# A change to a kernel

A Trainium2 kernel in Tile. Each change is traced through the code before it is run; then its result is given, and at the end why.

## The inputs

From the reference program:

~~~python
D_MODEL = 1024
BATCH = 1
SEQ = 512
DEPTH = 4
N_MIXERS = 3
N_MLA_LAYERS = (DEPTH + 2) // 3
N_SWA_LAYERS = (DEPTH + 1) // 3
N_FOX_LAYERS = DEPTH // 3
BLOCK = 128
NEG_INF = -1e30
RMS_EPS = 1e-6
LN_EPS = 1e-5
DEEPNORM_ALPHA = (2 * DEPTH) ** 0.25
DEEPNORM_BETA = (8 * DEPTH) ** -0.25
MLA_HEADS = 16
MLA_NOPE_DIM = 64
MLA_ROPE_DIM = 32
MLA_V_DIM = 64
MLA_Q_RANK = 384
MLA_KV_RANK = 256
ROPE_THETA = 10000.0
MLA_WIDTH = MLA_HEADS * MLA_V_DIM
MLA_IN = MLA_Q_RANK + MLA_KV_RANK + MLA_ROPE_DIM + MLA_WIDTH
SWA_Q_HEADS = 16
SWA_KV_HEADS = 4
SWA_GROUP = SWA_Q_HEADS // SWA_KV_HEADS
SWA_HEAD_DIM = 64
WINDOW = 128
SWA_WIDTH = SWA_Q_HEADS * SWA_HEAD_DIM
SWA_KV_WIDTH = SWA_KV_HEADS * SWA_HEAD_DIM
SWA_IN = 2 * SWA_WIDTH + 2 * SWA_KV_WIDTH
FOX_HEADS = 16
FOX_HEAD_DIM = 64
FOX_WIDTH = FOX_HEADS * FOX_HEAD_DIM
FOX_IN = 4 * FOX_WIDTH + FOX_HEADS
kernel_name = "hybrid_mla_swa_fox_deepnorm"
_drawn_inputs = setup_inputs
def setup_inputs(seed: int = 0) -> dict:
    key = jax.random.key(seed)
    ks = jax.random.split(key, 16)
    def nrm(k, shape, scale):
        return jax.random.normal(k, shape, jnp.float32) * scale
    return {
        "x": nrm(ks[0], (BATCH, SEQ, D_MODEL), 1.0),
        "ln_g": 1.0 + nrm(ks[1], (DEPTH, D_MODEL), 0.02),
        "ln_b": nrm(ks[2], (DEPTH, D_MODEL), 0.02),
        "mla_w_in": nrm(ks[3], (N_MLA_LAYERS, D_MODEL, MLA_IN), D_MODEL ** -0.5),
        "mla_q_norm": 1.0 + nrm(ks[4], (N_MLA_LAYERS, MLA_Q_RANK), 0.02),
        "mla_w_q_up": nrm(ks[5], (N_MLA_LAYERS, MLA_Q_RANK, MLA_HEADS * (MLA_NOPE_DIM + MLA_ROPE_DIM)), MLA_Q_RANK ** -0.5),
        "mla_kv_norm": 1.0 + nrm(ks[6], (N_MLA_LAYERS, MLA_KV_RANK), 0.02),
        "mla_w_kv_up": nrm(ks[7], (N_MLA_LAYERS, MLA_KV_RANK, MLA_HEADS * (MLA_NOPE_DIM + MLA_V_DIM)), MLA_KV_RANK ** -0.5),
        "mla_w_out": nrm(ks[8], (N_MLA_LAYERS, MLA_WIDTH, D_MODEL), DEEPNORM_BETA * MLA_WIDTH ** -0.5),
        "swa_w_in": nrm(ks[9], (N_SWA_LAYERS, D_MODEL, SWA_IN), D_MODEL ** -0.5),
        "swa_sinks": nrm(ks[10], (N_SWA_LAYERS, SWA_Q_HEADS), 0.5),
        "swa_w_out": nrm(ks[11], (N_SWA_LAYERS, SWA_WIDTH, D_MODEL), DEEPNORM_BETA * SWA_WIDTH ** -0.5),
        "fox_w_in": nrm(ks[12], (N_FOX_LAYERS, D_MODEL, FOX_IN), D_MODEL ** -0.5),
        "fox_b_f": jax.random.uniform(ks[13], (N_FOX_LAYERS, FOX_HEADS), jnp.float32, 1.0, 4.0),
        "fox_w_out": nrm(ks[14], (N_FOX_LAYERS, FOX_WIDTH, D_MODEL), DEEPNORM_BETA * FOX_WIDTH ** -0.5),
    }
def setup_inputs(seed=0):
    import zlib
    import numpy as np
    out = dict(_drawn_inputs(seed))
    spreads = {}
    factors = {'mla_q_norm': 8.0, 'mla_kv_norm': 8.0, 'swa_sinks': 8.0, 'fox_b_f': 2.877}
    for name, (base, spread) in spreads.items():
        noise = np.random.default_rng([zlib.crc32(name.encode()), seed]).standard_normal(out[name].shape)
        drawn = base * np.exp(spread * noise) if base else spread * noise
        out[name] = jnp.asarray(drawn.astype(out[name].dtype))
    for name, factor in factors.items():
        out[name] = (out[name] * factor).astype(out[name].dtype)
    return out
~~~

## The kernel

This version passes the check below.

~~~python
import math
from contextlib import ExitStack
from itertools import chain, islice
import numpy as np
import concourse.bass as bass
import concourse.tile as tile
from concourse import mybir
from concourse._compat import with_exitstack
from concourse.masks import make_identity
F32 = mybir.dt.float32
F32R = mybir.dt.float32r
AF = mybir.ActivationFunctionType
ALU = mybir.AluOpType
PSUM = bass.MemoryType.PSUM
DRAM = bass.MemoryType.DRAM
D = 1024
S = 512
NT = S // 128
DEPTH = 4
H = 16
NP = H // 2
ALPHA = float((2 * DEPTH) ** 0.25)
LN_EPS = 1e-5
RMS_EPS = 1e-6
QR, KR = 384, 256
NEG = 1e30
DVE_LO = "OT"
SUB = 1024
T_ORDER = (((0, 0), (0, 1)), ((1, 0), (1, 1)), ((0, 2), (1, 2)), ((2, 0), (2, 1)), ((0, 3), (1, 3)), ((2, 2), (2, 3)))
FOX_FIRST = (("K", 0), ("Q", 0), ("G", 0), ("K", 1), ("Q", 1), ("G", 1))
FOX_REST = (("Q", 2), ("K", 2), ("V", 1), ("Q", 3), ("K", 3), ("G", 2), ("Q", 4), ("K", 4), ("V", 2), ("G", 3), ("Q", 5), ("K", 5),
            ("G", 4), ("Q", 6), ("K", 6), ("G", 5), ("V", 3), ("Q", 7), ("K", 7), ("G", 6), ("G", 7))
def layer_units(kind):
    u = []
    if kind == 0:
        for t in range(3):
            u += [("T", t, 0, SUB), ("T", t, 1, SUB)]
        def V(qd):
            return [("V", qd, 0, 512)]
        u += [("G", 0, 0, SUB), ("G", 1, 0, SUB), ("QK", 0, 0, SUB)] + V(0)
        for p in range(NP - 1):
            u.append(("QK", p + 1, 0, SUB))
            if p % 2:
                u += V((p + 1) // 2)
            if p + 2 < NP:
                u.append(("G", p + 2, 0, SUB))
    elif kind == 1:
        u += [("V", 0, 0, SUB), ("V", 0, 1, SUB), ("K", 0, 0, SUB), ("K", 1, 0, SUB), ("Q", 0, 0, SUB), ("G", 0, 0, SUB),
              ("Q", 1, 0, SUB)]
        for p in range(NP - 1):
            u.append(("G", p + 1, 0, SUB))
            if p + 2 < NP:
                u.append(("Q", p + 2, 0, SUB))
    else:
        u += [("V", 0, 0, SUB), ("V", 0, 1, SUB), ("F", 0, 0, SUB)]
        for n, a in FOX_FIRST + FOX_REST:
            u += [(n, a, 0, SUB), (n, a, 1, SUB)] if n == "V" else [(n, a, 0, SUB)]
    for t in range(2):
        u += [("O", t, s, SUB) for s in range(4)]
    return u
def all_units():
    out = []
    off = 0
    for layer in range(DEPTH):
        for (n, a, b, c) in layer_units(layer % 3):
            out.append(((layer, n, a, b), off, c))
            off += 128 * c
    return out, off
def pack_weights(inp):
    units, total = all_units()
    flat = np.zeros((total,), np.float32)
    def kblk(w, lo=0, hi=None):
        k = w.shape[0] // 128
        return w.reshape(k, 128, w.shape[1])[lo:hi].transpose(1, 0, 2).reshape(128, -1)
    for (layer, n, a, b), off, c in units:
        kind, j = layer % 3, layer // 3
        if kind == 0:
            w_in, w_out = inp["mla_w_in"][j], inp["mla_w_out"][j]
            if n == "T":
                ro = QR + KR
                kr = w_in[:, ro:ro + 32]
                ks = np.concatenate([kr[:, 16:], kr[:, :16]], 1)
                w = np.concatenate([w_in[:, :ro], kr, kr, ks, ks], 1)[:, a * 256:(a + 1) * 256]
                v = kblk(w, 4 * b, 4 * b + 4)
            elif n == "QK":
                wq = inp["mla_w_q_up"][j]
                wk = inp["mla_w_kv_up"][j].reshape(KR, H, 128)[:, 2 * a:2 * a + 2, :64].reshape(KR, 128)
                parts = []
                for h in (2 * a, 2 * a + 1):
                    wh = wq[:, h * 96:(h + 1) * 96]
                    nope, r1, r2 = wh[:, :64], wh[:, 64:80], wh[:, 80:96]
                    cols = [nope, r1, r2, r2, r1] if h % 2 == 0 else [r1, r2, r2, r1, nope]
                    parts.append(kblk(np.concatenate(cols, 1)))
                v = np.concatenate(parts + [kblk(wk)], 1)
            elif n == "V":
                wv = inp["mla_w_kv_up"][j].reshape(KR, H, 128)[:, 4 * a:4 * a + 4, 64:].reshape(KR, 256)
                v = kblk(wv)
            elif n == "G":
                g0 = QR + KR + 32
                v = kblk(w_in[:, g0 + a * 128:g0 + (a + 1) * 128])
        elif kind == 1:
            w_in, w_out = inp["swa_w_in"][j], inp["swa_w_out"][j]
            if n == "V":
                v = kblk(w_in[:, 1280:1536], 4 * b, 4 * b + 4)
            elif n in ("K", "Q", "G"):
                g0 = {"Q": 0, "K": 1024, "G": 1536}[n]
                v = kblk(w_in[:, g0 + a * 128:g0 + (a + 1) * 128])
        else:
            w_in, w_out = inp["fox_w_in"][j], inp["fox_w_out"][j]
            if n == "V":
                v = kblk(w_in[:, 2048 + a * 256:2048 + (a + 1) * 256], 4 * b, 4 * b + 4)
            elif n in ("K", "Q", "G", "F"):
                g0 = {"Q": 0, "K": 1024, "F": 3072, "G": 3088}[n]
                v = kblk(w_in[:, g0 + a * 128:g0 + (a + 1) * 128])
        if n == "O":
            v = kblk(w_out[:, a * 512:(a + 1) * 512], 2 * b, 2 * b + 2)
        flat[off:off + 128 * c] = v.reshape(-1)
    return flat
def shape_consts():
    mask = np.zeros((128, S), np.float32)
    r = np.arange(128)
    mask[:, S - 128:] = np.where(r[None, :] <= r[:, None], 0.0, NEG)
    inv = (np.float32(10000.0) ** (-np.arange(0, 32, 2, dtype=np.float32) / np.float32(32))).astype(np.float32)
    ang = np.arange(S, dtype=np.float32)[:, None] * inv[None, :]
    cos, sin = np.cos(ang).astype(np.float32), np.sin(ang).astype(np.float32)
    c0 = -(96.0 ** -0.5)
    rope = np.concatenate([cos.T, cos.T, -sin.T, sin.T], 0) * c0
    nope = np.full((64, S), c0)
    cs = np.stack([np.concatenate([nope, rope], 0), np.concatenate([rope, nope], 0)], 1).astype(np.float32)
    cc = np.concatenate([cos] * 4, 1)
    ss = np.concatenate([-sin, sin] * 2, 1)
    krt = np.stack([cc, ss], 1).reshape(NT, 128, 2, 64).transpose(1, 0, 2, 3).astype(np.float32)
    slopes = 2.0 ** (-8.0 * np.arange(1, H + 1, dtype=np.float32) / H)
    dist = (r[:, None] + 128 - np.arange(256)[None, :]).astype(np.float32)
    ok = (dist >= 0) & (dist < 128)
    ali = np.where(ok[None], slopes[:, None, None].astype(np.float32) * dist[None], NEG).astype(np.float32)
    return {
        "mask": mask,
        "cs": np.ascontiguousarray(cs),
        "krt": np.ascontiguousarray(krt),
        "alibi": np.ascontiguousarray(ali.transpose(1, 0, 2)),
    }
class Net:
    def __init__(self, ctx, tc, t):
        self.tc, self.nc, self.t = tc, tc.nc, t
        nc = self.nc
        pool = lambda name, bufs, **k: ctx.enter_context(tc.tile_pool(name=name, bufs=bufs, **k))
        self.const = pool("const", 1)
        self.p_xT = pool("xT", 1)
        self.p_vo = pool("vo", 5)
        self.p_wr = pool("wr", 3)
        self.p_wh = pool("wh", 8)
        self.p_qk = pool("qk", 2)
        self.p_kk = pool("kk", 4)
        self.p_pt = pool("pt", 3)
        self.p_p = pool("p", 2)
        self.p_g = pool("g", 4)
        self.p_o = pool("o", 2)
        self.p_hc = pool("hc", 1)
        self.p_cq = pool("cq", 1)
        self.p_s = pool("s", 6)
        self.p_st = pool("st", 2)
        self.ps_p = pool("ps_p", 3, space=PSUM)
        self.ps_s = pool("ps_s", 2, space=PSUM)
        self.ps_t = pool("ps_t", 2, space=PSUM)
        self.ps_o = pool("ps_o", 1, space=PSUM)
        self.dram = pool("dr", 1, space=DRAM)
        units, _ = all_units()
        self.units = units
        self.index = {u[0]: i for i, u in enumerate(units)}
        self.split_done = 0
        self.raw_done = 0
        self.raw, self.wh = {}, {}
        self.n = 0
        self.layer = 0
        self.tail_of = 0
        self.hold = len(units)
        self.pending = []
        self.x_dram = self.dram.tile([NT, 128, D], F32, tag="xd", name="xd")
        self.c_dram = self.dram.tile([H, S], F32, tag="cd", name="cd")
        self.ident = self.const.tile([128, 128], F32, tag="ident", name="ident")
        make_identity(nc, self.ident)
        self.half = self.const.tile([128, 8], F32, tag="half", name="half")
        nc.vector.memset(self.half[:], -0.5)
    def nm(self, s):
        self.n += 1
        return f"{s}_{self.n}"
    def load_consts(self):
        nc, t = self.nc, self.t
        self.mask = self.const.tile([128, S], F32, tag="mask", name="mask")
        nc.sync.dma_start(self.mask[:], t["mask"])
        self.cs = self.const.tile([128, 2, S], F32, tag="cs", name="cs")
        nc.sync.dma_start(self.cs[:], t["cs"])
        self.gain = self.const.tile([128, 2, 5], F32, tag="gain", name="gain")
        nc.sync.dma_start(self.gain[:], t["gain"])
        self.sink = self.const.tile([128, H], F32, tag="sink", name="sink")
        nc.sync.dma_start(self.sink[:], t["sinks"][0:1, :].to_broadcast([128, H]))
        self.nsink = self.const.tile([128, H], F32, tag="nsink", name="nsink")
        nc.vector.tensor_scalar(self.nsink[:], self.sink[:], -1.0, None, op0=ALU.mult)
        self.bf = self.const.tile([H, 1], F32, tag="bf", name="bf")
        nc.sync.dma_start(self.bf[:], t["bf"])
    def _raw(self, i):
        while self.raw_done <= i and self.raw_done < len(self.units):
            k = self.raw_done
            _, off, c = self.units[k]
            r = self.p_wr.tile([128, SUB], F32, tag="wr", name=self.nm("wr"))
            self.nc.sync.dma_start(r[:, :c], self.t["w"][off:off + 128 * c].rearrange("(p n) -> p n", p=128))
            self.raw[k] = r
            self.raw_done += 1
    def _wtile(self, k):
        layer, name, a, b = self.units[k][0]
        if (name == "T" or (name == "V" and layer % 3)) and a == 0:
            pool, tag = ((self.p_qk, "qk"), (self.p_pt, "PT"))[b]
        elif name == "O" and a == 1 and b < 2:
            if b == 0:
                self.cq_w = self.p_cq.tile([128, 4, SUB], F32R, tag="cq", name=self.nm("wo"))
            return [self.cq_w[:, 2 * b + i, :] for i in range(2)]
        else:
            pool, tag = self.p_wh, "wh"
        return [pool.tile([128, SUB], F32R, tag=tag, name=self.nm("w")) for _ in range(2)]
    def _split(self, i):
        nc = self.nc
        while self.split_done <= i and self.split_done < len(self.units):
            k = self.split_done
            u = self.units[k][0]
            if u[0] > self.layer or (u[1] == "O" and u[2] == 1 and u[0] >= self.tail_of):
                return
            c = self.units[k][2]
            self._raw(k)
            w = self._wtile(k)
            r = self.raw.pop(k)
            nc.scalar.copy(w[0][:, :c], r[:, :c])
            eng = nc.vector if self.units[k][0][1] in DVE_LO else nc.gpsimd
            for a in range(0, c, 512):
                b = min(a + 512, c)
                eng.tensor_tensor(w[1][:, a:b], r[:, a:b], w[0][:, a:b].bitcast(F32), op=ALU.subtract)
            self.wh[k] = w
            self.split_done += 1
            self._raw(k + 2)
    def W(self, *key):
        i = self.index[key]
        self._split(max(i, min(i + 3, self.hold)))
        return self.wh[i]
    def mm(self, out, l, r, start, stop):
        self.nc.tensor.matmul(out, l, r, start=start, stop=stop)
    def lo(self, out, src, hi, eng=None):
        (eng or self.nc.vector).tensor_tensor(out, src, hi.bitcast(F32), op=ALU.subtract)
    def bank(self):
        return self.ps_p.tile([128, 512], F32, tag="pp", name=self.nm("pp"))
    def tproj_steps(self, w, off, nk, xh, xl, done, per=4):
        seq = [(0, 0, k) for k in range(nk)] + [(0, 1, k) for k in range(nk)] + [(1, 0, k) for k in range(nk)]
        w = w()
        ps = self.bank()
        for i, (wi, xi, k) in enumerate(seq):
            self.mm(ps[:], w[wi][:, off + k * 128:off + (k + 1) * 128], (xl if xi else xh)(k), i == 0, i == len(seq) - 1)
            if i % per == per - 1 and i + 1 < len(seq):
                yield
        done(ps)
        yield
    def xproj(self, key, done):
        return self.tproj_steps(lambda: self.W(*key), 0, 8, self.xh, self.xl, done)
    def run(self, *gens):
        for g in gens:
            for _ in g:
                pass
    def tokproj_steps(self, out, ws, n, lhs, tb, ks, start, stop, per=8):
        seq = [(k, a, b) for k in ks for (a, b) in ((0, 0), (1, 0), (0, 1))]
        for i, (k, a, b) in enumerate(seq):
            w, off = ws(k)
            self.mm(out, lhs(k, a, tb), w[b][:, off:off + n], start and i == 0, stop and i == len(seq) - 1)
            if i % per == per - 1:
                yield
    def x_transposes(self, xt, tb):
        nc = self.nc
        for g in range(2):
            ps = self.ps_t.tile([128, 512], F32, tag="pt", name=self.nm("pxt"))
            for k in range(4):
                c = (4 * g + k) * 128
                v = ps[:, k * 128:(k + 1) * 128]
                nc.tensor.transpose(v, xt[:, c:c + 128], self.ident[:])
            src = ps[:].rearrange("p (k n) -> p k n", n=128)
            hi = self.xT[:, 0, 4 * g:4 * g + 4, tb * 128:(tb + 1) * 128]
            lo = self.xT[:, 1, 4 * g:4 * g + 4, tb * 128:(tb + 1) * 128]
            nc.scalar.copy(hi, src)
            self.lo(lo, src, hi)
    def xh(self, k):
        return self.xT[:, 0, k, :]
    def xl(self, k):
        return self.xT[:, 1, k, :]
    def xblk(self, k, a, tb):
        return self.xT[:, a, k, tb * 128:(tb + 1) * 128]
    def gate_fin(self, ps):
        nc = self.nc
        g = self.p_g.tile([128, S], F32, tag="g", name=self.nm("g"))
        nc.scalar.activation(g[:], ps[:], AF.Tanh, scale=0.5)
        nc.vector.scalar_tensor_tensor(g[:], in0=g[:], scalar=1.0, in1=ps[:], op0=ALU.add, op1=ALU.mult)
        return g
    def gate(self, key, store, p):
        def done(ps):
            store[p] = self.gate_fin(ps)
        return self.xproj(key, done)
    def v_fin(self, v2, ps, tb):
        nc = self.nc
        src = ps.rearrange("p (h d) -> p h d", d=64)
        nc.scalar.activation(v2[:, tb, :, 0:64], src, AF.Copy, scale=0.5)
        nc.vector.scalar_tensor_tensor(v2[:, tb, :, 64:128], in0=src, scalar=0.5, in1=v2[:, tb, :, 0:64].bitcast(F32),
                                       op0=ALU.mult, op1=ALU.subtract)
    def vproj(self, keys, nk, lhs, store, qd, tbs=range(NT)):
        per = 4 if len(keys) == 2 else nk
        ps = None
        for tb in tbs:
            if tb == NT - 1:
                self.flush()
            ws = [self.W(*k) for k in keys]
            if qd not in store:
                store[qd] = self.p_vo.tile([128, NT, 4, 128], F32R, tag="vo", name=self.nm("v"))
            if tb % 2 == 0:
                ps = self.bank()
            out = ps[:, tb % 2 * 256:tb % 2 * 256 + 256]
            yield from self.tokproj_steps(out, lambda k: (ws[k // per], (k % per) * 256), 256, lhs, tb, range(nk), True, True,
                                            8 if nk == 8 else 6)
            self.v_fin(store[qd], out, tb)
        yield
    def softmax_tail(self, Ps, m, sums, h, sink=None):
        nc = self.nc
        if sink is not None:
            nc.vector.tensor_scalar(m[:], m[:], self.nsink[:, h:h + 1], None, op0=ALU.min)
        for v, c in Ps:
            nc.scalar.activation(v, v, AF.Exp, bias=m[:, c:c + 1], scale=-1.0, accum_out=sums[:, c:c + 1])
        if sink is not None:
            es = self.p_s.tile([128, NT], F32, tag="es", name=self.nm("es"))
            nc.scalar.activation(es[:], m[:], AF.Exp, bias=self.sink[:, h:h + 1], scale=1.0)
            nc.vector.tensor_tensor(sums[:], sums[:], es[:], op=ALU.add)
        rs = self.p_s.tile([128, NT], F32, tag="rs", name=self.nm("rs"))
        nc.vector.reciprocal(rs[:], sums[:])
        for v, c in Ps:
            if c == NT - 1:
                nc.scalar.activation(v, v, AF.Copy, scale=rs[:, c:c + 1])
            else:
                nc.gpsimd.tensor_tensor(v, v, rs[:, c:c + 1].to_broadcast([128, v.shape[1]]), op=ALU.mult)
    def ptile(self, qb):
        return self.p_p.tile([128, 128 * (qb + 1)], F32, tag=f"P{qb}", name=self.nm("P"))
    def attn_s(self, h, st):
        env = {}
        def step(qb):
            if qb == 0:
                env["passes"] = st["passes"](h)
                env["bias"] = st["bias"](h)
                env["m"] = self.p_s.tile([128, NT], F32, tag="m", name=self.nm("m"))
                env["P"] = []
            n = 128 * (qb + 1)
            ps = self.ps_s.tile([128, 512], F32, tag="ss", name=self.nm("ss"))
            for i, (q, k) in enumerate(env["passes"]):
                self.mm(ps[:, :n], q[:, qb * 128:(qb + 1) * 128], k[:, :n], i == 0, i == len(env["passes"]) - 1)
            P = self.ptile(qb)
            env["bias"](qb, ps, P, env["m"])
            env["P"].append((P[:, :n], qb))
            if qb == NT - 1:
                sums = self.p_s.tile([128, NT], F32, tag="sm", name=self.nm("sm"))
                self.softmax_tail(env["P"], env["m"], sums, h)
                st["P"][h] = env["P"]
        return [lambda qb=qb: step(qb) for qb in range(NT)]
    CAUSAL_BANKS = ((0,), (1,), (2, 3))
    def pt_evac(self, ps, n):
        nc = self.nc
        pt = self.p_pt.tile([128, 2, 512], F32R, tag="PT", name=self.nm("PT"))
        nc.scalar.copy(pt[:, 0, :n], ps[:, :n])
        self.lo(pt[:, 1, :n], ps[:, :n], pt[:, 0, :n])
        return pt
    def attn_t(self, h, st):
        nc = self.nc
        def step(kbs):
            Ps = [v for v, _ in st["P"][h]]
            ps = self.ps_t.tile([128, 512], F32, tag="pt", name=self.nm("ptt"))
            c, locs = 0, []
            for kb in kbs:
                locs.append((kb, c))
                for qb in range(kb, NT):
                    nc.tensor.transpose(ps[:, c:c + 128], Ps[qb][:, kb * 128:(kb + 1) * 128], self.ident[:])
                    c += 128
            pt = self.pt_evac(ps, c)
            for kb, c0 in locs:
                st["PT"].setdefault(h, []).append((pt, c0, kb * 128, (NT - kb) * 128, kb))
        return [lambda k=k: step(k) for k in self.CAUSAL_BANKS]
    def attn_pv(self, h, st):
        nc = self.nc
        v2 = st["v2"](h)
        o_ps = self.ps_o.tile([128, 512], F32, tag="oo", name=self.nm("oo"))
        items = st["PT"].pop(h)
        nmm = 2 * len(items)
        i = 0
        for pt, c0, q0, n, kb in items:
            for a in range(2):
                self.mm(o_ps[:, q0:q0 + n], v2(kb), pt[:, a, c0:c0 + n], st["start"](kb) and a == 0, i == nmm - 1)
                i += 1
        p, odd = divmod(h, 2)
        if not odd:
            st["o"] = self.p_o.tile([128, S], F32, tag="o", name=self.nm("o"))
        o = st["o"]
        hc = self.p_hc.tile([128, S], F32, tag="hc", name=self.nm("hc"))
        a, b = (slice(64, 128), slice(0, 64)) if odd else (slice(0, 64), slice(64, 128))
        nc.scalar.copy(hc[a, :], o_ps[b, :])
        nc.vector.tensor_tensor(o[a, :], o_ps[a, :], hc[a, :], op=ALU.add)
        if odd:
            g = st["gate"].pop(p)
            if p % 2 == 0:
                st["oT"].append(self.p_vo.tile([128, 2, 2, S], F32R, tag="vo", name=self.nm("oT")))
            oT = st["oT"][-1]
            nc.gpsimd.tensor_tensor(o[:], o[:], g[:], op=ALU.mult)
            nc.scalar.copy(oT[:, p % 2, 0, :], o[:])
            self.lo(oT[:, p % 2, 1, :], o[:], oT[:, p % 2, 0, :], nc.gpsimd)
    def out_begin(self, layer, st):
        st["acc"] = {}
        st["stat"] = self.p_st.tile([128, NT, 2, 6], F32, tag="stat", name=self.nm("stat"))
        def steps():
            self.load_residual(layer, st)
            for tb in range(3):
                yield from self.out_mm(layer, st, 0, tb, list(range(6)), False)
            for tb in range(3):
                yield from self.out_mm(layer, st, 0, tb, [6], False)
            yield from self.out_mm(layer, st, 0, 3, list(range(7)), False)
            yield from self.out_mm(layer, st, 1, 0, list(range(6)), False)
        st["of"] = steps()
    def out_part(self, layer, st, n):
        if "of" not in st:
            self.out_begin(layer, st)
        yield from islice(st["of"], n)
    def out_mm(self, layer, st, half, tb, ks, stop):
        if (half, tb) not in st["acc"]:
            if (half, tb) in ((0, 3), (1, 0)):
                st["acc"][(half, tb)] = self.ps_s.tile([128, 512], F32, tag="ss", name=self.nm("po"))
            else:
                st["acc"][(half, tb)] = self.bank()
        out = st["acc"][(half, tb)][:]
        oT = st["oT"]
        return self.tokproj_steps(out, lambda k: (self.W(layer, "O", half, k // 2), (k % 2) * 512), 512,
                                  lambda k, a, b: oT[k // 2][:, k % 2, a, b * 128:(b + 1) * 128], tb, ks, ks[0] == 0, stop, 3)
    def out_res(self, layer, st, half, tb, out):
        nc = self.nc
        r = st["r"][tb][:, half * 512:(half + 1) * 512]
        nc.vector.scalar_tensor_tensor(r, in0=r, scalar=ALPHA, in1=out, op0=ALU.mult, op1=ALU.add)
        nc.vector.bn_stats(st["stat"][:, tb, half, :], r)
    def load_residual(self, layer, st):
        nc = self.nc
        st["r"] = []
        for tb in range(NT):
            r = self.p_kk.tile([128, D], F32, tag="kk", name=self.nm("r"))
            src = self.t["x"][tb * 128:(tb + 1) * 128, :] if layer == 0 else self.x_dram[tb]
            nc.sync.dma_start(r[:], src)
            st["r"].append(r)
    def load_gb(self, layer, st):
        nc = self.nc
        gb = []
        for n in ("ln_g", "ln_b"):
            for c in range(0, D, 512):
                r = self.ptile(3) if n == "ln_g" else self.p_o.tile([128, 512], F32, tag="o", name=self.nm(n))
                nc.sync.dma_start(r[:], self.t[n][layer:layer + 1, c:c + 512].to_broadcast([128, 512]))
                gb.append(r)
        st["gb"] = gb
    def layernorm(self, layer, st, tb):
        nc = self.nc
        r = st["r"][tb]
        mv = self.p_s.tile([128, 2], F32, tag="mv", name=self.nm("mv"))
        rstd = self.p_s.tile([128, 1], F32, tag="ve", name=self.nm("ve"))
        with self.tc.high_priority():
            nc.vector.bn_aggr(mv[:], st["stat"][:, tb].rearrange("p a b -> p (a b)"))
            nc.vector.tensor_scalar(rstd[:], mv[:, 1:2], LN_EPS, None, op0=ALU.add)
            nc.gpsimd.tensor_tensor(rstd[:], rstd[:], self.half[:, 0:1], op=ALU.pow)
        halves = [r[:, c * 512:(c + 1) * 512] for c in range(2)]
        for c, v in enumerate(halves):
            nc.vector.scalar_tensor_tensor(v, in0=v, scalar=mv[:, 0:1], in1=st["gb"][c][:], op0=ALU.subtract, op1=ALU.mult)
        for c, v in enumerate(halves):
            nc.vector.scalar_tensor_tensor(v, in0=v, scalar=rstd[:], in1=st["gb"][2 + c][:], op0=ALU.mult, op1=ALU.add)
        dst = self.t["out"][tb * 128:(tb + 1) * 128, :] if layer == DEPTH - 1 else self.x_dram[tb]
        nc.sync.dma_start(dst, r[:])
    def run_heads(self, layer, st, fills, pre=iter(()), npre=3):
        st["P"], st["PT"], st["oT"] = {}, {}, []
        for f in st["s_fn"](0, st):
            f()
            self.run(islice(pre, npre))
        self.run(pre)
        for h in range(H - 2):
            sn, tn = st["s_fn"](h + 1, st), st["t_fn"](h, st)
            slots = [sn[:2], sn[2:3], sn[3:]] + [[t] for t in tn] + [[], [lambda: self.attn_pv(h, st)]]
            gens, total = fills[h]
            n, done = len(slots), 0
            gen = chain.from_iterable(gens)
            for i, sl in enumerate(slots):
                for f in sl:
                    f()
                want = (total * (i + 1) + n - 1) // n
                while done < want:
                    next(gen, None)
                    done += 1
            self.run(gen)
        with self.tc.manual_schedule(engines={mybir.EngineType.PE}):
            self.tail(layer, st)
    def tail(self, layer, st):
        h = H - 2
        self.tail_of = layer + 1
        sn, tn, tl = st["s_fn"](h + 1, st), st["t_fn"](h, st), st["t_fn"](h + 1, st)
        f = lambda n: [lambda: self.run(self.out_part(layer, st, n))]
        seq = sn[:2] + tn[:1] + sn[2:3] + tn[1:2] + sn[3:] + tn[2:] + f(4) + [lambda: self.attn_pv(h, st)] + f(6)
        seq += tl[:1] + f(1) + tl[1:] + f(3) + [lambda: self.attn_pv(h + 1, st)] + f(99)
        for s in seq:
            s()
        self.finish(layer, st)
    def finish(self, layer, st):
        nc = self.nc
        last = layer == DEPTH - 1
        self.load_gb(layer, st)
        self.layer = layer + 1
        for tb in range(NT):
            self.run(self.out_mm(layer, st, 0, tb, [7], True))
            self.out_res(layer, st, 0, tb, st["acc"][(0, tb)][:])
        if not last:
            self.new_xT()
        for tb in range(NT):
            self.run(self.out_mm(layer, st, 1, tb, list(range(8)) if tb else [6, 7], True))
            self.out_res(layer, st, 1, tb, st["acc"][(1, tb)][:])
            self.layernorm(layer, st, tb)
            if tb and not last:
                self.x_transposes(st["r"][tb - 1], tb - 1)
        if not last:
            self.pending.append(lambda: self.x_transposes(st["r"][NT - 1], NT - 1))
    def flush(self):
        while self.pending:
            self.pending.pop(0)()
    def new_xT(self):
        self.xT = self.p_xT.tile([128, 2, 8, S], F32R, tag="xT", name=self.nm("xT"))
    def mla(self, layer):
        nc = self.nc
        j = layer // 3
        st = {"gate": {}, "outs": None}
        krt = self.p_g.tile([128, NT, 2, 64], F32, tag="g", name=self.nm("krt"))
        nc.sync.dma_start(krt[:], self.t["krt"])
        cqk = [self.p_kk.tile([128, 1024], F32, tag="kk", name=self.nm("cqk")) for _ in range(NT)]
        ssq = self.p_s.tile([128, 4, NT], F32, tag="ssq", name=self.nm("ssq"))
        pieces = {0: [(0, 256, 0)], 1: [(0, 128, 1), (128, 128, 2)], 2: [(0, 128, 3)]}
        rr = self.p_s.tile([128, NT, 2], F32, tag="rr", name=self.nm("rr"))
        def t_block(t, tb, out):
            ws = [self.W(layer, "T", t, 0), self.W(layer, "T", t, 1)]
            self.run(self.tokproj_steps(out, lambda k: (ws[k // 4], (k % 4) * 256), 256, self.xblk, tb, range(8), True, True))
            nc.vector.tensor_copy(cqk[tb][:, t * 256:(t + 1) * 256], out)
            for o, n, c in pieces[t]:
                jk = self.ptile(1 + tb % 2)
                nc.scalar.activation(jk[:, :n], out[:, o:o + n], AF.Square, accum_out=ssq[:, c, tb:tb + 1])
        def t_norm(tb):
            x = cqk[tb]
            for a, n in ((0, QR), (1, KR)):
                v = rr[:, tb, a:a + 1]
                nc.vector.tensor_tensor(v, ssq[:, 2 * a, tb:tb + 1], ssq[:, 2 * a + 1, tb:tb + 1], op=ALU.add)
                nc.vector.tensor_scalar(v, v, 1.0 / n, RMS_EPS, op0=ALU.mult, op1=ALU.add)
            with self.tc.high_priority():
                nc.gpsimd.tensor_tensor(rr[:, tb, :], rr[:, tb, :], self.half[:, :2], op=ALU.pow)
            nc.vector.tensor_scalar(x[:, QR:QR + KR], x[:, QR:QR + KR], rr[:, tb, 1:2], None, op0=ALU.mult)
            nc.vector.tensor_scalar(x[:, :QR], x[:, :QR], rr[:, tb, 0:1], None, op0=ALU.mult)
            a, b = x[:, 640:704], x[:, 704:768]
            nc.vector.tensor_tensor(a, a, krt[:, tb, 0, :], op=ALU.mult)
            nc.vector.tensor_tensor(b, b, krt[:, tb, 1, :], op=ALU.mult)
            nc.vector.tensor_tensor(a, a, b, op=ALU.add)
        self.hold = self.index[(layer, "T", 2, 1)]
        for pair in T_ORDER:
            ps = self.bank()
            if pair[0] == (2, 2):
                self.hold = len(self.units)
            if pair[0] == (0, NT - 1):
                self.flush()
            for i, (t, tb) in enumerate(pair):
                t_block(t, tb, ps[:, i * 256:(i + 1) * 256])
            for t, tb in pair:
                if t == 2:
                    t_norm(tb)
        for p in range(2):
            self.run(self.gate((layer, "G", p, 0), st["gate"], p))
        cT = self.p_cq.tile([128, 2, 5, S], F32R, tag="cq", name=self.nm("cT"))
        for c in (3, 4, 0, 1, 2):
            ps = self.ps_t.tile([128, 512], F32, tag="pt", name=self.nm("pc"))
            for tb in range(NT):
                nc.tensor.transpose(ps[:, tb * 128:(tb + 1) * 128], cqk[tb][:, c * 128:(c + 1) * 128], self.ident[:])
            g = self.gain[:, j, c:c + 1]
            nc.scalar.activation(cT[:, 0, c, :], ps[:], AF.Copy, scale=g)
            nc.vector.scalar_tensor_tensor(cT[:, 1, c, :], in0=ps[:], scalar=g, in1=cT[:, 0, c, :].bitcast(F32),
                                           op0=ALU.mult, op1=ALU.subtract)
        ps = self.ps_t.tile([128, 512], F32, tag="pt", name=self.nm("pkr"))
        for tb in range(NT):
            nc.tensor.transpose(ps[:64, tb * 128:(tb + 1) * 128], cqk[tb][:, 640:704], self.ident[:])
        kt = [[self.p_kk.tile([128, 2, S], F32R, tag="kk", name=self.nm("kt")) for _ in range(2)] for _ in range(2)]
        for odd in range(2):
            rows = slice(0, 64) if odd else slice(64, 128)
            t = kt[odd][0]
            nc.scalar.copy(t[rows, 0, :], ps[:64, :])
            self.lo(t[rows, 1, :], ps[:64, :], t[rows, 0, :])
            nc.sync.dma_start(kt[odd][1][rows].bitcast(F32), t[rows].bitcast(F32))
        cqh, cql = (lambda k: cT[:, 0, k, :]), (lambda k: cT[:, 1, k, :])
        ckh, ckl = (lambda k: cT[:, 0, 3 + k, :]), (lambda k: cT[:, 1, 3 + k, :])
        qt = {}
        def kproj(p):
            def done(ps):
                for odd in range(2):
                    rows = slice(64, 128) if odd else slice(0, 64)
                    t = kt[odd][p % 2]
                    nc.scalar.copy(t[rows, 0, :], ps[rows, :])
                    self.lo(t[rows, 1, :], ps[rows, :], t[rows, 0, :])
            return self.tproj_steps(lambda: self.W(layer, "QK", p, 0), 768, 2, ckh, ckl, done, 3)
        def qproj(h):
            p, odd = divmod(h, 2)
            def done(ps):
                nc.vector.tensor_tensor(ps[:], ps[:], self.cs[:, odd, :], op=ALU.mult)
                t = self.p_qk.tile([128, 2, S], F32R, tag="qk", name=self.nm("q"))
                nc.scalar.copy(t[:, 0, :], ps[:])
                self.lo(t[:, 1, :], ps[:], t[:, 0, :])
                qt[h] = t
            return self.tproj_steps(lambda: self.W(layer, "QK", p, 0), 384 * odd, 3, cqh, cql, done, 3)
        def passes(h):
            p, odd = divmod(h, 2)
            q, k = qt.pop(h), kt[odd][p % 2]
            return [(q[:, 0, :], k[:, 0, :]), (q[:, 0, :], k[:, 1, :]), (q[:, 1, :], k[:, 0, :])]
        def bias(h):
            def f(qb, ps, P, m):
                n = 128 * (qb + 1)
                nc.vector.tensor_tensor_reduce(out=P[:, :n], in0=ps[:, :n], in1=self.mask[:, S - n:], scale=1.0, scalar=3e38,
                                               op0=ALU.add, op1=ALU.min, accum_out=m[:, qb:qb + 1])
            return f
        vs = {}
        vlhs = lambda k, a, tb: cT[:, a, 3 + k, tb * 128:(tb + 1) * 128]
        vp = lambda qd, tbs=range(NT): self.vproj([(layer, "V", qd, 0)], 2, vlhs, vs, qd, tbs)
        gp = lambda p: self.gate((layer, "G", p, 0), st["gate"], p)
        st.update(passes=passes, bias=bias, start=lambda kb: kb == 0, s_fn=self.attn_s, t_fn=self.attn_t,
                  v2=lambda h: (lambda kb: vs[h // 4][:, kb, h % 4, :]))
        self.run(kproj(0), qproj(0))
        fills = []
        op = lambda n: self.out_part(layer, st, n)
        for p in range(NP - 1):
            g = gp(p + 2) if p + 2 < NP else iter(())
            fills.append(([kproj(p + 1), qproj(2 * p + 2), islice(g, 3)], 8))
            fills.append(([qproj(2 * p + 3)] + ([vp((p + 1) // 2)] if p % 2 else []) + [g], 11 if p % 2 else 6))
        fills[12] = (fills[12][0] + [op(4)], 9)
        fills[13] = (fills[13][0] + [op(6)], 9)
        self.run_heads(layer, st, fills, chain(qproj(1), vp(0)), 5)
    def swa(self, layer):
        nc = self.nc
        st = {"gate": {}, "outs": None}
        ali = self.p_cq.tile([128, H, 256], F32, tag="cq", name=self.nm("ali"))
        nc.sync.dma_start(ali[:], self.t["alibi"])
        vs = {}
        self.run(self.vproj([(layer, "V", 0, 0), (layer, "V", 0, 1)], 8, self.xblk, vs, 0))
        kt = {}
        self.run(self.kproj((layer, "K", 0, 0), kt, 0), self.kproj((layer, "K", 1, 0), kt, 1))
        qt = {}
        qp = lambda p: self.qproj((layer, "Q", p, 0), qt, p)
        gp = lambda p: self.gate((layer, "G", p, 0), st["gate"], p)
        def s_fn(h, st):
            env = {}
            kv = h // 4
            def step(qb):
                if qb == 0:
                    env["m"] = self.p_s.tile([128, NT], F32, tag="m", name=self.nm("m"))
                    env["passes"] = self.stacked_passes(qt, *kt[kv // 2], h, kv % 2)
                    if h % 2 == 1:
                        qt.pop(h // 2)
                    env["P"] = []
                if qb % 2 == 0:
                    env["ps"] = self.ps_s.tile([128, 2, 256], F32, tag="ss", name=self.nm("ss"))
                ps, m, pss = env["ps"], env["m"], env["passes"]
                P = self.ptile(qb)
                k0, n = (0, 128) if qb == 0 else ((qb - 1) * 128, 256)
                for a, (q, k) in enumerate(pss):
                    self.mm(ps[:, qb % 2, 256 - n:], q[:, qb * 128:(qb + 1) * 128], k[:, k0:k0 + n], a == 0, a == len(pss) - 1)
                nc.vector.tensor_tensor_reduce(out=P[:, :n], in0=ps[:, qb % 2, 256 - n:], in1=ali[:, h, 256 - n:],
                                               scale=1.0, scalar=3e38, op0=ALU.add, op1=ALU.min,
                                               accum_out=m[:, qb:qb + 1])
                env["P"].append((P[:, :n], qb))
                if qb == NT - 1:
                    sums = self.p_s.tile([128, NT], F32, tag="sm", name=self.nm("sm"))
                    self.softmax_tail(env["P"], m, sums, h, sink=True)
                    st["P"][h] = env["P"]
            return [lambda qb=qb: step(qb) for qb in range(NT)]
        def t_fn(h, st):
            def step(kbs):
                Ps = [v for v, _ in st["P"][h]]
                blk = lambda qb, own: Ps[qb][:, -128:] if own else Ps[qb][:, :128]
                ps = self.ps_t.tile([128, 512], F32, tag="pt", name=self.nm("ptt"))
                c, locs = 0, []
                for kb in kbs:
                    locs.append((kb, c))
                    for qb in (kb, kb + 1):
                        if qb < NT:
                            nc.tensor.transpose(ps[:, c:c + 128], blk(qb, qb == kb), self.ident[:])
                            c += 128
                pt = self.pt_evac(ps, c)
                for kb, c0 in locs:
                    st["PT"].setdefault(h, []).append((pt, c0, kb * 128, min(256, (NT - kb) * 128), kb))
                if len(st["PT"][h]) == NT:
                    a = st["PT"][h]
                    st["PT"][h] = [a[0], a[2], a[1], a[3]]
            return [lambda k=k: step(k) for k in ((0, 1), (2, 3))]
        st.update(start=lambda kb: kb == 0, s_fn=s_fn, t_fn=t_fn, v2=lambda h: (lambda kb: vs[0][:, kb, h // 4, :]))
        self.run(qp(0), gp(0), qp(1))
        fills = []
        for p in range(NP - 1):
            fills.append(([gp(p + 1)], 6))
            fills.append(([qp(p + 2)] if p + 2 < NP else [self.out_part(layer, st, 6)], 6))
        self.run_heads(layer, st, fills)
    def k_fin(self, ps):
        nc = self.nc
        kl = self.p_kk.tile([128, 2, S], F32R, tag="kk", name=self.nm("kl"))
        kd = self.p_kk.tile([128, 2, S], F32R, tag="kk", name=self.nm("kd"))
        nc.scalar.copy(kl[:, 0, :], ps[:])
        self.lo(kl[:, 1, :], ps[:], kl[:, 0, :])
        for odd in range(2):
            rows = slice(64 * odd, 64 * odd + 64)
            for half in range(2):
                nc.sync.dma_start(kd[64 * half:64 * half + 64, odd, :].bitcast(F32), kl[rows, 0, :].bitcast(F32))
        return kd, kl
    def kproj(self, key, store, p):
        def done(ps):
            store[p] = self.k_fin(ps)
        return self.xproj(key, done)
    def qproj(self, key, store, p):
        nc = self.nc
        def done(ps):
            t = self.p_qk.tile([128, 2, S], F32R, tag="qk", name=self.nm("q"))
            for odd in range(2):
                own = slice(64 * odd, 64 * odd + 64)
                oth = slice(64 - 64 * odd, 128 - 64 * odd)
                nc.scalar.activation(t[own, odd, :], ps[own, :], AF.Copy, scale=-0.125)
                nc.vector.scalar_tensor_tensor(t[oth, odd, :], in0=ps[own, :], scalar=-0.125, in1=t[own, odd, :].bitcast(F32),
                                               op0=ALU.mult, op1=ALU.subtract)
            store[p] = t
        return self.xproj(key, done)
    def stacked_passes(self, qt, kd, kl, h, kside):
        odd = h % 2
        q = qt[h // 2][:, odd, :]
        rows = slice(64 * odd, 64 * odd + 64)
        if odd == kside:
            return [(q, kd[:, kside, :]), (q[rows], kl[rows, 1, :])]
        return [(q, kd[:, kside, :]), (q[rows], kl[rows, 1, :])]
    def fox(self, layer):
        nc = self.nc
        st = {"gate": {}, "outs": None}
        vs, qt, kt = {}, {}, {}
        vp = lambda qd, tbs=range(NT): self.vproj([(layer, "V", qd, 0), (layer, "V", qd, 1)], 8, self.xblk, vs, qd, tbs)
        env = {}
        self.run(vp(0), self.xproj((layer, "F", 0, 0), lambda ps: env.update(ps=ps)))
        ps = env["ps"]
        z = self.p_g.tile([H, S], F32, tag="g", name=self.nm("z"))
        e = self.p_g.tile([H, S], F32, tag="g", name=self.nm("e"))
        nc.vector.tensor_scalar(z[:], ps[:H, :], self.bf[:, 0:1], None, op0=ALU.add)
        nc.scalar.activation(e[:], z[:], AF.Abs)
        nc.scalar.activation(e[:], e[:], AF.Exp, scale=-1.0)
        nc.scalar.activation(e[:], e[:], AF.Ln, bias=1.0)
        nc.vector.tensor_scalar(z[:], z[:], 0.0, None, op0=ALU.min)
        nc.vector.tensor_tensor(z[:], z[:], e[:], op=ALU.subtract)
        cum = self.p_g.tile([H, S], F32, tag="g", name=self.nm("cum"))
        nc.vector.memset(e[:], 1.0)
        nc.vector.tensor_tensor_scan(cum[:], e[:], z[:], 0.0, op0=ALU.mult, op1=ALU.add)
        nc.sync.dma_start(self.c_dram[:], cum[:])
        cb = self.p_cq.tile([128, 2, 2, S], F32, tag="cq", name=self.nm("cb"))
        def load_c(h):
            b = h % 2
            nc.sync.dma_start(cb[:, b, 0, :], self.c_dram[h:h + 1, :].to_broadcast([128, S]))
            v = lambda i: cb[:, b, i, :].rearrange("p (a n) -> p a n", n=128)
            nc.gpsimd.tensor_tensor(v(1), v(0), self.mask[:, S - 128:].unsqueeze(1).to_broadcast([128, NT, 128]), op=ALU.add)
        def bias(h):
            load_c(h)
            b = h % 2
            def f(qb, ps, P, m):
                n = 128 * qb
                if qb:
                    nc.vector.tensor_tensor_reduce(out=P[:, :n], in0=ps[:, :n], in1=cb[:, b, 0, :n], scale=1.0, scalar=3e38,
                                                   op0=ALU.add, op1=ALU.min, accum_out=m[:, qb:qb + 1])
                nc.vector.tensor_tensor_reduce(out=P[:, n:n + 128], in0=ps[:, n:n + 128], in1=cb[:, b, 1, n:n + 128], scale=1.0,
                                               scalar=(m[:, qb:qb + 1] if qb else 3e38), op0=ALU.add, op1=ALU.min,
                                               accum_out=m[:, qb:qb + 1])
            return f
        def passes(h):
            p, odd = divmod(h, 2)
            r = self.stacked_passes(qt, kt[p][0], kt[p][1], h, odd)
            if odd:
                qt.pop(p), kt.pop(p)
            return r
        qp = lambda p: self.qproj((layer, "Q", p, 0), qt, p)
        kp = lambda p: self.kproj((layer, "K", p, 0), kt, p)
        gp = lambda p: self.gate((layer, "G", p, 0), st["gate"], p)
        st.update(passes=passes, bias=bias, start=lambda kb: kb == 0, s_fn=self.attn_s, t_fn=self.attn_t,
                  v2=lambda h: (lambda kb: vs[h // 4][:, kb, h % 4, :]))
        make = {"Q": qp, "K": kp, "G": gp, "V": vp}
        self.run(*(make[n](a) for n, a in FOX_FIRST))
        rest = chain.from_iterable(make[n](a) for n, a in FOX_REST)
        fills = [([islice(rest, 12)], 12) for _ in range(H - 4)]
        fills += [([rest, self.out_part(layer, st, n)], 4 + n) for n in (4, 6)]
        self.run_heads(layer, st, fills)
@with_exitstack
def trunk(ctx, tc, t):
    net = Net(ctx, tc, t)
    nc = net.nc
    x0 = []
    for tb in range(NT):
        r = net.p_kk.tile([128, D], F32, tag="kk", name=net.nm("x0"))
        nc.sync.dma_start(r[:], t["x"][tb * 128:(tb + 1) * 128, :])
        x0.append(r)
    net._raw(1)
    net.load_consts()
    net.new_xT()
    for tb in range(NT):
        net.x_transposes(x0[tb], tb)
    for layer in range(DEPTH):
        (net.mla, net.swa, net.fox)[layer % 3](layer)
def kernel(**inputs):
    import concourse.bacc as bacc
    from concourse.bass_utils import run_bass_kernel_spmd
    inp = {k: np.asarray(v) for k, v in inputs.items()}
    nm = inp["mla_q_norm"].shape[0]
    gain = np.concatenate([inp["mla_q_norm"], inp["mla_kv_norm"]], 1).reshape(nm, 5, 128).transpose(2, 0, 1)
    arrays = {
        "x": inp["x"].reshape(S, D),
        "ln_g": inp["ln_g"],
        "ln_b": inp["ln_b"],
        "gain": gain,
        "sinks": inp["swa_sinks"],
        "bf": inp["fox_b_f"].reshape(H, 1),
        "w": pack_weights(inp),
    }
    arrays.update(shape_consts())
    arrays = {k: np.ascontiguousarray(v) for k, v in arrays.items()}
    nc = bacc.Bacc("TRN2", target_bir_lowering=False, num_devices=1)
    t, feed = {}, {}
    for k, v in arrays.items():
        t[k] = nc.dram_tensor(f"in_{k}", v.shape, mybir.dt.from_np(v.dtype), kind="ExternalInput").ap()
        feed[f"in_{k}"] = v
    t["out"] = nc.dram_tensor("out", (S, D), F32, kind="ExternalOutput").ap()
    with tile.TileContext(nc, schedule_with_timeline_sim=True) as tc:
        trunk(tc, t)
    r = run_bass_kernel_spmd(nc, [feed], core_ids=[0])
    return r.results[0]["out"].reshape(1, S, D)
~~~

## The check

Each version is built for the chip and then run in the instruction-level simulator with its race detector on. The run must end, and the outputs must be finite and agree with the reference within bounds. A version can fail by a data race, a semaphore race, a deadlock, NaN or inf, wrong values, a read of memory that it has not written, or a refusal by the build. The simulator fills memory that was never written with NaN and refuses most reads of bytes that still belong to an earlier tile. Tile gives a tile its slot at its first write; tiles of one tag take their slots in the order in which the code first writes them, while other ready work may be reordered; a deadlock over slots is found when the kernel is built.

## Change 1, to the kernel above

~~~diff
--- before.py
+++ after.py
@@ -149,7 +149,7 @@
         self.p_xT = pool("xT", 1)
         self.p_vo = pool("vo", 5)
         self.p_wr = pool("wr", 3)
-        self.p_wh = pool("wh", 8)
+        self.p_wh = pool("wh", 7)
         self.p_qk = pool("qk", 2)
         self.p_kk = pool("kk", 4)
         self.p_pt = pool("pt", 3)
~~~

### Trace

1. One hunk: `pool("wh", 8)` becomes `pool("wh", 7)`. It touches the SBUF pool `p_wh`, tag "wh", tiles `[128, SUB]` F32R of 4096 bytes per partition. No shape, index, PSUM bank, operand or instruction changes.

2. Space falls by 4 KiB per partition, so no refusal for space arises.

3. Users of "wh": the `else` branch of `_wtile` returns two tiles per unit. `w[0]` (hi) is first written by `nc.scalar.copy`, `w[1]` (lo) by `tensor_tensor(..., op=ALU.subtract)`. Units ("T",0,b) and non-MLA ("V",0,b) go to "qk"/"PT"; ("O",1,0) and ("O",1,1) go to "cq". Eight slots hold four units; seven hold three and one hi tile. With first writes in code order, wh tile n needs one of the earlier seven released. If those are needed longer, it waits.

4. Does the lookahead alone deadlock? `W` calls `_split(max(i, min(i + 3, self.hold)))`, so units i..i+3 are traced before unit i's matmuls: eight tiles. The eighth, lo of unit i+3, waits for a slot of unit i. Outside the tail other ready work may be reordered, so the matmuls on unit i can go first. They need only tiles of unit i. This costs a stall and forms no cycle on its own.

5. MLA "T" phase: T0 sits in qk/PT; T1 and T2 take four wh units, eight tiles. After (0,0),(0,1), `T_ORDER` traces (1,0),(1,1),(0,2),(1,2),(2,0),(2,1),(0,3),(1,3),(2,2),(2,3). T1 is last read at (1,3), after (2,0) needs T2. In `tokproj_steps` the triple (0,1) reads `w[1]`, so (2,0) at k=4..7 needs lo of ("T",2,1), the eighth tile, while T1's four tiles await (1,3).

6. Can (1,3) overtake (2,0)? Banks of tag "pp", 3 slots, one per pair: P1..P6. P4 is first written by (2,0) k=0, which needs only hi of ("T",2,0), tile 5. P5 is first written by (0,3), and P1/P2 are released by then, since their readers are the `cqk` copy and the Square. P5 can therefore be obtained while (2,0) is stalled at k=4. The Square scratch `ptile(1 + tb % 2)` needs care: tb=3 uses tag P2. Its writes in order are (0,1),(1,1)x2,(2,1),(0,3),(1,3),(2,3). The Square of (1,3) waits behind (2,1), but T1's release needs only the matmuls of (1,3). Those matmuls share bank P5 with (0,3), whose readers include a Square ordered after that of (2,1). A same-bank pair of two engines within one tile is serialized, so the matmuls of (1,3) wait for the Square of (0,3). That waits for the Square of (2,1), which waits for the matmuls of (2,1), which need tile 8, which needs T1 released by (1,3). This closes a cycle, already in layer 0.

7. Independent check in the tail, under `manual_schedule(engines={PE})`. ("O",0,0..3) are four wh units, eight tiles. `out_begin` runs half 0: tb 0..2 with k=0..5, tb 0..2 with k=[6], then tb 3 with k=0..6. k=6 reads ("O",0,3) hi and lo (`k // 2 = 3`). ("O",0,0) is last read by tb 3 at k=0,1, traced after the k=[6] steps.

8. Are both inside the tail? Each k gives 3 matmuls and `per=3`, so one yield per k. Before the tail MLA takes 4+6=10 yields, SWA 6, FOX 10. The k=[6] steps are yields 19..21, so they and tb 3 fall under `f(99)` in the tail. The body of `manual_schedule` is not printed. With PE in traced order, tb 0 k=6 needs tile 8 and every O0 tile is held until tb 3, behind it on the same queue.

9. Does the cycle hold without that order? tb 3 accumulates in an "ss" tile that is first written in the tail. Its k=0,1 need only `oT[0]`, so a free scheduler could hoist it. The tail cycle therefore rests on the fixed PE order, while the cycle of step 6 rests on tag order and bank serialization.

10. Values, uninitialised reads and races: every wh tile is still written before `W` returns it, and slot reuse waits on release. Fewer slots alter neither the data nor the ordering edges.

11. Weighing: two places need eight wh tiles live at once, the T phase (`self.hold` set to ("T",2,1) caps it at exactly eight) and the half-0 output projection. With seven slots, lo of ("T",2,1) never obtains a slot, and lo of ("O",0,3) would meet the same fate in the tail. The forecast is a slot deadlock found when the kernel is built, before any simulation.

Verdict before the run: it deadlocks (chance of passing: 4 in 100).

### Result

The version deadlocked.

~~~text
DeadlockException: Deadlock detected!
Tile wr_63_563 (needed by I-564, InstDMACopy from kernel.py::207) is waiting for a slot of tag 'wr' of pool 'wr' (bufs=3); all of that tag's slots are held by wr_35_239, wr_38_246, wr_44_308.
Tile w_43_304 (needed by I-306, InstTensorTensor from kernel.py::236) is waiting for a slot of tag 'wh' of pool 'wh' (bufs=7); all of that tag's slots are held by w_30_227, w_31_228, w_33_234, w_34_235, w_36_241, w_37_242, w_42_303.
If the tiles on a line above must be live at the same time, raise bufs= for their tag or give some of them another tag.
  line 833, in kernel: with tile.TileContext(nc, schedule_with_timeline_sim=True) as tc:
~~~

## Trying a fix

Step 6 found it: `w_43_304` is the lo tile of ("T",2,1); T1 holds `w_30_227` to `w_34_235`, while `w_36_241`, `w_37_242`, `w_42_303` are T2's. `wr_63_563` queues behind the held raws. Finish T1 before T2; step 7's tail fault needs the same cure.

~~~diff
--- before.py
+++ after.py
@@ -27,5 +27,5 @@
 DVE_LO = "OT"
 SUB = 1024
-T_ORDER = (((0, 0), (0, 1)), ((1, 0), (1, 1)), ((0, 2), (1, 2)), ((2, 0), (2, 1)), ((0, 3), (1, 3)), ((2, 2), (2, 3)))
+T_ORDER = (((0, 0), (0, 1)), ((1, 0), (1, 1)), ((0, 2), (1, 2)), ((0, 3), (1, 3)), ((2, 0), (2, 1)), ((2, 2), (2, 3)))
 FOX_FIRST = (("K", 0), ("Q", 0), ("G", 0), ("K", 1), ("Q", 1), ("G", 1))
 FOX_REST = (("Q", 2), ("K", 2), ("V", 1), ("Q", 3), ("K", 3), ("G", 2), ("Q", 4), ("K", 4), ("V", 2), ("G", 3), ("Q", 5), ("K", 5),
@@ -415,9 +415,8 @@
         def steps():
             self.load_residual(layer, st)
-            for tb in range(3):
+            for tb in range(NT):
                 yield from self.out_mm(layer, st, 0, tb, list(range(6)), False)
-            for tb in range(3):
+            for tb in range(NT):
                 yield from self.out_mm(layer, st, 0, tb, [6], False)
-            yield from self.out_mm(layer, st, 0, 3, list(range(7)), False)
             yield from self.out_mm(layer, st, 1, 0, list(range(6)), False)
         st["of"] = steps()
~~~

T1's last reads now precede T2's first, and ("O",0,0) is last read at tb 3, k=1, before any k=6 needs ("O",0,3). Each eighth tile thus waits only on earlier work. The steps still total 34 yields, and each sum keeps its k order. The new risk is that tb 3 takes its "ss" slot earlier, but the scores of head 15 are already traced. Another seven-slot overlap elsewhere is the remaining doubt; passing is likely. Chance of passing: 86 in 100.

The patched version passed the check.

The run confirms that seven "wh" slots suffice with both reorderings; the patched version was not run on a chip. It cures the T-phase fault. No run tested either hunk alone, so the tail hunk rests on the printed order. Given up: T2's projections and `t_norm` for tb 0 and 1 no longer come before (0,3), and tb 3 takes its "ss" slot earlier.

## Why change 1 failed

The deciding rule is that a tile waiting for a slot must wait only on reads that can go before the work that needs it. It comes from the slot rule of the check, `T_ORDER`, and the three matmuls per k in `tokproj_steps`, which read both tiles of a unit. Before the change the eighth slot covered the overlap of T1 and T2, with `self.hold` stopping the lookahead there, and also the four ("O",0,b) units in the tail.

On a chip. The build stops while the instructions are being ordered, so no program exists and nothing reaches a chip.

The trace in hindsight. Steps 5 and 6 decided it, and they hold for the tile that waits.

Step 8 is false in "fall under `f(99)`". The tail's `f(4)`, `f(6)`, `f(1)`, `f(3)` take 14 yields first. In MLA and FOX (10 before the tail), yields 19 and 20 fall in `f(6)`, 21 in `f(1)`, and tb 3 started in `f(3)`. In SWA only yield 21 onward reaches `f(99)`. All still lie in the tail.

Steps 8 and 9 rested on the unprinted `manual_schedule`, and the first build stopped in the T phase of layer 0, so the tail fault was never seen. The patched version mends that place too and passed, which does not show that the tail would have failed. The message does not name step 6's link through the Squares. Step 6 lists one P2 write for (1,3), but `pieces[1]` gives it two, as for (1,1); the chain is unchanged.

To carry over. When `bufs` of a pool is lowered, count the tiles of that tag whose first read comes before the last read of the earlier ones in the traced order, and those first written between them that are still to be read, here two per weight unit. Then test whether bank sharing, another tag's write order or a fixed engine order blocks the reads that would free a slot. Moving those last reads ahead of the work that needs the new tile can lower the count.
